# A change to a kernel

A Trainium2 kernel in raw Bass. Each change is traced through the code before it is run; then its result is given, and at the end why.

## The inputs

From the reference program:

~~~python
D_MODEL = 1024
BATCH = 1
SEQ = 256
DEPTH = 2
DEC_BATCH = 1
DEC_SEQ = 512
PAST_LEN = 128
GRID_W = 64
HEAD_DIM = 64
BRANCH_WIDTH = 256
N_BRANCHES = 4
NA_HEADS = 4
NA_KH_MAX = 8
NA_KW = 16
NA_QBLK_W = 16
NA_KBLK_W = NA_QBLK_W + NA_KW
ML_HEADS = 4
ML_CHUNK = 64
ML_N_GATES = 4
CONV_WIDTH = 31
ATT_Q_HEADS = 4
ATT_KV_HEADS = 2
ATT_GROUP = ATT_Q_HEADS // ATT_KV_HEADS
ATT_QBLK = 128
ROPE_THETA = 10000.0
ROPE_AXIS_DIM = HEAD_DIM // 2
MOE_GROUPS = 4
MOE_EXPERTS_PER_GROUP = 4
MOE_N_EXPERTS = MOE_GROUPS * MOE_EXPERTS_PER_GROUP
MOE_TOP_K = 2
MOE_D_EXPERT = 256
NORM_EPS = 1e-6
NEG_INF = -1e30
F32 = jnp.float32
NA_COLS = 3 * NA_HEADS * HEAD_DIM
ML_COLS = 4 * ML_HEADS * HEAD_DIM + ML_N_GATES * ML_HEADS
CONV_COLS = 2 * BRANCH_WIDTH
ATT_COLS = (ATT_Q_HEADS + 2 * ATT_KV_HEADS) * HEAD_DIM
IN_COLS = NA_COLS + ML_COLS + CONV_COLS + ATT_COLS
kernel_name = 'hybrid_bidir_encoder_na_mlstm_conv_gqa_hmoe'
~~~

The reference program's inputs, by name, type and shape:

~~~text
x_prompt: float32 [1, 256, 1024]
x_sample: float32 [1, 512, 1024]
norm_mix_g: float32 [2, 1024]
w_in: float32 [2, 1024, 2832]
na_rpb: float32 [2, 4, 15, 31]
ml_gate_b: float32 [2, 4, 4]
ml_norm_g: float32 [2, 256]
conv_dw_w: float32 [2, 31, 256]
conv_dw_b: float32 [2, 256]
conv_norm_g: float32 [2, 256]
conv_norm_b: float32 [2, 256]
att_q_norm_g: float32 [2, 64]
att_k_norm_g: float32 [2, 64]
w_branch: float32 [2, 4, 256, 1024]
w_gate: float32 [2, 1024, 4096]
b_gate: float32 [2, 4096]
w_out: float32 [2, 1024, 1024]
norm_ffn_g: float32 [2, 1024]
moe_w_group: float32 [2, 1024, 4]
moe_b_group: float32 [2, 4]
moe_w_expert: float32 [2, 1024, 4, 4]
moe_b_expert: float32 [2, 4, 4]
moe_w1: float32 [2, 16, 1024, 256]
moe_w3: float32 [2, 16, 1024, 256]
moe_w2: float32 [2, 16, 256, 1024]
final_norm_g: float32 [1024]
~~~

## The kernel

This version passes the check below. Parts that the changes do not touch are left out, as marked.

~~~python
from contextlib import ExitStack
import numpy as np
import concourse.bass as bass
from concourse import mybir
F32 = mybir.dt.float32
ALU = mybir.AluOpType
ACT = mybir.ActivationFunctionType
AX = mybir.AxisListType
P = 128
D = 1024
KD = D // P
L = 2
GROUPS = [(0, 2), (2, 4)]
T = sum(n for _, n in GROUPS)
TOK = T * P
HALF = TOK // 2
GRID = 64
HD = 64
# ... lines 19 to 23 left out
NBR = 4
NG = 4
NE = 16
DE = 256
TOP = 2
SPARE = 12
assert TOP * TOK // (P + 1) <= SPARE
PER_EXPERT = T
BLOCKS = NE * PER_EXPERT
EPS = 1e-6
NEG = -1e30
CHUNKS = 16
MIX_CHUNKS = 14
CW = KD * 512
UW = KD * 2 * DE
EW = UW + 2 * D
SLOTS = 4
LAST = NE - 1
# ... lines 42 to 44 left out
ATT_UNITS = T * HEADS
ATT_PAIRS = ATT_UNITS // 2
PP_GMIX, PP_GFFN, PP_CW, PP_CB, PP_GB, PP_BG = 0, 8, 16, 78, 80, 81
# ... lines 48 to 55 stand in the diff
    def __call__(self, ins, sem=None):
        sem = self.chain if sem is None else sem
        ins.then_inc(sem, 1)
        self.n[sem.num] = self.n.get(sem.num, 0) + 1
        self.eng.wait_ge(sem, self.n[sem.num])
def tile_group(tile):
    return 0 if tile < GROUPS[0][1] else 1
PROJ_UNITS = {"at": 6, "nv": 6, "mo": 6, "mg": 2}
# ... lines 64 to 69 stand in the diff
    return CHUNK_NAMES.index("mo" if name == "mg" else f"gate{u // 2}" if name == "gate" else name)
def schedule():
    steps, count, at = [], {}, {}
# ... lines 73 to 87 left out
    gates_left = iter([(g, r) for g in range(GATE_PAIRS) for r in range(PRODUCTS)])
# ... lines 89 to 188 left out
    for n, after in ((1, (2, 3)), (1, (4, 5)), (1, ())):
        gate(n)
        for t in after:
# ... lines 192 to 198 stand in the diff
    for kind, i, key in steps:
        units_of[kind] = i + 1
# ... lines 201 to 204 left out
    tt, ts_, stt = nc.vector.tensor_tensor, nc.vector.tensor_scalar, nc.vector.scalar_tensor_tensor
    reduce_, scan, activate = nc.vector.tensor_reduce, nc.vector.tensor_tensor_scan, nc.scalar.activation
    ctx = ExitStack()
    with ctx:
        def sb(name, shape):
            return ctx.enter_context(nc.sbuf_tensor(name, shape, F32))
        def once(name):
            return ctx.enter_context(nc.semaphore(name))
        layer_sems = []
        def sem(name):
            s = ctx.enter_context(nc.semaphore(name))
            layer_sems.append(s.num)
            return s
        x = sb("x", [P, T, D])
        hT = sb("hT", [P, KD, TOK])
        ring = sb("ring", [P, 2, CW])
# ... lines 221 to 225 left out
        consts = sb("consts", [P, C_N])
# ... lines 227 to 231 left out
        dg = sb("dg", [P, 2, 512])
# ... lines 233 to 236 left out
        slots = ctx.enter_context(nc.sbuf_tensor("slots", [P, T * TOP], mybir.dt.uint32))
        table_e = ctx.enter_context(nc.sbuf_tensor("table_e", [P, SPARE + 2], mybir.dt.int32))
        table_b = ctx.enter_context(nc.sbuf_tensor("table_b", [P, SPARE + 1], mybir.dt.int32))
        wr_sb = am_rows[:, 0:KD * (NG + NE)]
        ident = consts[:, C_ID:C_ID + P]
        cos = consts[:, C_COS:C_COS + 384].rearrange("p (t d) -> p t d", t=T)
        sin = consts[:, C_SIN:C_SIN + 384].rearrange("p (t d) -> p t d", t=T)
        win = consts[:, C_WIN:C_WIN + GRID]
        tri = consts[:, C_TRI:C_TRI + 256].rearrange("p (d t) -> p d t", d=2)
        iota = consts[:, C_IOTA:C_IOTA + SPARE]
# ... lines 247 to 252 stand in the diff
        naqk = reg_a[:, 0:4 * TOK].rearrange("p (j t) -> p j t", j=4)
        nav = reg_a[:, 3072:4608].rearrange("p (t c) -> p t c", t=T)
# ... lines 255 to 261 left out
        mT = reg_b[:, 0:KD * TOK].rearrange("p (k t) -> p k t", k=KD)
# ... lines 263 to 268 left out
        def weights_of(name, g):
            w = ring[:, chunk_of(name, g) % 2, :].rearrange("p (k n) -> p k n", k=KD)
# ... lines 271 to 291 left out
        down_slot = [oT_flat[:, UW:EW], ring[:, 0, 0:2 * D], reg_b[:, UW:EW], reg_a[:, 4608 - 2 * D:4608]]
# ... lines 293 to 299 left out
        bg_half = small[:, 320:352]
        rt = small[:, 352:1024]
# ... lines 302 to 311 stand in the diff
        head_in, params_in, gain_row_in = [once("head_in0"), once("head_in1")], once("params_in"), once("gain_row_in")
        gate_out, gates_back, wb_in = ([once(f"{name}{s}") for s in range(2)] for name in ("gate_out", "gates_back", "wb_in"))
        chunk_in = [sem("chunk_in0"), sem("chunk_in1")]
        bias_in_sem, wr_in = sem("bias_in"), sem("wr_in")
        up_in, down_in = [sem(f"up_in{s}") for s in range(SLOTS)], [sem(f"down_in{s}") for s in range(SLOTS)]
# ... lines 317 to 335 left out
        sq_done, var_done, rs_done, rows_scaled = sem("sq_done"), sem("var_done"), sem("rs_done"), sem("rows_scaled")
        wr_done, lg_done, counted, count_mm = sem("wr_done"), sem("lg_done"), sem("counted"), sem("count_mm")
        gated, merged, out_mm, out_ev = sem("gated"), sem("merged"), sem("out_mm"), sem("out_ev")
# ... lines 339 to 344 stand in the diff
        v_exp, hid_done = sem("v_exp"), sem("hid_done")
        down_mm, y_ev, y_out = sem("down_mm"), sem("y_ev"), [sem("y_out0"), sem("y_out1")]
# ... lines 347 to 355 left out
        gain = probT[:, :, :].rearrange("p s c -> p (s c)")
        hb = reg_a[:, 0:2 * D].rearrange("p (s d) -> p s d", s=2)
        gate_cols = mix_squares[:, 0:T * P].rearrange("p (t r) -> p t r", t=T)
        w_top = [rt[:, 144 + T * c:144 + T * (c + 1)] for c in range(TOP)]
        def y_back(t, c):
            if t < 3:
                return oT_flat[:, (TOP * t + c) * D:(TOP * t + c + 1) * D]
            if t == 3:
                return reg_b[:, 3 * D + c * D:3 * D + (c + 1) * D]
            return wide[:, (TOP * (t - 4) + c) * D:(TOP * (t - 4) + c + 1) * D]
        def gather(pool, t, c):
            i = TOP * t + c
            pool.indirect_dma_start(
                out=y_back(t, c), out_offset=None, in_=blocks,
                in_offset=bass.IndirectOffsetOnAxis(ap=slots[:, i:i + 1], axis=0)).then_inc(gathered[t], 16)
        def load_params(sp, layer):
            sp.dma_start(gain, gain_in[layer:layer + 1, :].to_broadcast([P, D])).then_inc(gain_row_in, 16)
            if layer < L:
                sp.dma_start(pp[:, :], pp_in[layer]).then_inc(params_in, 16)
                sp.dma_start(rows[:, :], rows_in[layer:layer + 1, :].to_broadcast([P, R_N])).then_inc(params_in, 16)
        def head_sync(sp, layer):
            if layer == 0:
                tile_of = lambda t: x_prompt[0, t * P:(t + 1) * P, :] if t < 2 else x_sample[0, (t - 2) * P:(t - 1) * P, :]
                sp.dma_start(x[:, 0, :], tile_of(0)).then_inc(x_in[0], 16)
                sp.dma_start(consts[:, 0:P], consts_in[:, 0:P]).then_inc(ident_in, 16)
                sp.dma_start(gain, gain_in[0:1, :].to_broadcast([P, D])).then_inc(gain_row_in, 16)
                sp.dma_start(ring[:, 0, 0:CW // 2], wd[0][:, 0:CW // 2]).then_inc(first_half, 16)
                sp.dma_start(x[:, 1, :], tile_of(1)).then_inc(x_in[1], 16)
                sp.dma_start(ring[:, 0, CW // 2:CW], wd[0][:, CW // 2:CW]).then_inc(head_in[0], 16)
                for t in range(2, T):
                    sp.dma_start(x[:, t, :], tile_of(t)).then_inc(x_in[t], 16)
                sp.dma_start(consts[:, P:C_N], consts_in[:, P:C_N]).then_inc(consts_done, 16)
                sp.dma_start(pp[:, :], pp_in[0]).then_inc(params_in, 16)
                sp.dma_start(rows[:, :], rows_in[0:1, :].to_broadcast([P, R_N])).then_inc(params_in, 16)
                sp.dma_start(ring[:, 1, :], wd[1]).then_inc(head_in[1], 16)
            else:
                for t in range(T):
                    sp.wait_ge(x_new, t + 1)
                    sp.dma_start(x_dram[t * P:(t + 1) * P, :], x[:, t, :]).then_inc(x_saved, 16)
                    if t == 3:
                        sp.dma_start(ring[:, 1, :], wd[layer * CHUNKS + 1]).then_inc(head_in[1], 16)
            sp.dma_start(wide[:, :], bias_in[layer]).then_inc(bias_in_sem, 16)
        def head_tensor(pe, layer):
            w = ring[:, 0, :].rearrange("p (k n) -> p k n", k=KD)
            def turn(t):
# ... lines 401 to 403 left out
                for k in range(KD):
                    mm = nc.tensor.transpose(bank[2 + k // 4][:, (k % 4) * P:(k % 4 + 1) * P],
                                             hb[:, t % 2, k * P:(k + 1) * P], ident)
                mm.then_inc(ht_mm, 1)
            pe.wait_ge(ident_in, 16)
            turn(0)
            for t in range(T):
                for k in range(KD):
# ... lines 412 to 421 left out
                    mm = nc.tensor.matmul(bank[t % 2][:, :], hT[:, k, t * P:(t + 1) * P], w[:, k, :], start=(k == 0),
                                          stop=(k == KD - 1))
                mm.then_inc(proj_mm, 1)
        def head_square(act, layer, t):
            act.wait_ge(x_in[t], 16) if layer == 0 else act.wait_ge(x_new, t + 1)
# ... lines 427 to 455 left out
        def rope(dve, done, part, piece):
# ... lines 457 to 459 left out
            qk, tmp, cols = atr[:, tiles, 0:384], rope_tmp[:, tiles, :], slice(18 + 18 * part, 36 + 18 * part)
# ... lines 461 to 478 left out
        def head_vector(dve, layer):
            done = Tally(dve, v_head)
            def combine(t):
                dve.wait_ge(gathered[t], 16 * TOP * layer)
# ... lines 483 to 485 left out
            def variance(t):
                dve.wait_ge(h_sq, t + 1)
                ts_(msq[:, 8 + t:9 + t], msq[:, t:t + 1], 1.0 / D, EPS, ALU.mult, ALU.add).then_inc(h_var, 1)
            def scale(t):
# ... lines 490 to 494 left out
                to = h_flat[:, t, :] if layer == L else hb[:, t % 2, :]
# ... lines 496 to 523 left out
        def rope_power(pool, part):
            cols = slice(18 + 18 * part, 36 + 18 * part)
            pool.wait_ge(mix_var, 1 + part)
            nc.gpsimd.tensor_tensor(rstd[:, cols], msq[:, cols], nhalf[:, 0:18], ALU.pow).then_inc(mix_rs, 1)
# ... lines 528 to 550 left out
        def load_chunk(sp, layer, c):
            sp.dma_start(ring[:, c % 2, :], wd[layer * CHUNKS + c]).then_inc(chunk_in[c % 2], 16)
        def load_gates(sp, layer, m):
            for s in range(2):
                sp.wait_ge(gate_out[s], 16 * (GATE_PAIRS * layer + 2 * m + 2))
            sp.dma_start(ring[:, m % 2, 0:NBR * TOK].rearrange("p (n t) -> p n t", n=NBR),
                         gate_dram[NBR * m:NBR * (m + 1)].rearrange("n p t -> p n t")).then_inc(gates_back[m % 2], 16)
        def load_branch(sp, layer, c):
            sp.dma_start((wide[:, :], reg_a[:, 0:CW])[c], wb[layer * 2 + c]).then_inc(wb_in[c], 16)
# ... lines 560 to 572 left out
        def mix_tensor(pe, layer):
            def proj(i, name, u):
# ... lines 575 to 579 left out
                for k in range(KD):
                    st = dict(start=(k == 0), stop=(k == KD - 1))
                    n = BW + GATE_ROWS if name == "mo" else 512
                    mm = nc.tensor.matmul(bank[i % 2][:, 0:n], hT[:, k, u * P:(u + 1) * P], w[:, k, 0:n], **st)
                mm.then_inc(proj_mm, 1)
            def gate_rows(i, name, u):
                pe.wait_ge(proj_ev[i % 2], i // 2)
                evicted(pe, at[("proj", "mo", T // 2 * (u + 1) - 1)])
                for t in range(T // 2):
                    mm = nc.tensor.transpose(bank[i % 2][:, t * P:(t + 1) * P], gate_cols[:, T // 2 * u + t, :], ident)
                mm.then_inc(proj_mm, 1)
            def product(i, name, g, r):
# ... lines 592 to 601 left out
                for k in range(4):
                    mm = nc.tensor.matmul(bank[i % 2][:, 0:HALF], w[:, k, :], a[:, k, :], start=(k == 0 and r in (0, 1, 3)),
                                          stop=(k == 3), skip_group_check=True)
                mm.then_inc(proj_mm, 1)
# ... lines 606 to 620 left out
            def ptrans(i, name, tile, hp):
                n = GROUPS[tile_group(tile)][1]
                for s in range(2):
# ... lines 624 to 626 left out
                    for k in range(n):
                        mm = nc.tensor.transpose(pt_bank[s][:, k * P:(k + 1) * P], prob[:, s, k * P:(k + 1) * P], ident)
                    mm.then_inc(pt_mm, 1)
            def attend(i, name, tile, hp):
# ... lines 631 to 636 left out
                for k in range(n):
                    for s in range(2):
                        v = (atr[:, first + k, 384 + HD * s:384 + HD * (s + 1)] if name == "at"
                             else nav[:, first + k, P * hp + HD * s:P * hp + HD * (s + 1)])
                        mm = nc.tensor.matmul(bank[7][HD * s:HD * (s + 1), 0:P], v, probT[:, s, k * P:(k + 1) * P],
                                              start=(k == 0), stop=(k == n - 1))
                mm.then_inc(pv_mm, 1)
            def turn(i, name, t):
# ... lines 645 to 669 left out
                for j, part in enumerate(parts):
                    mm = nc.tensor.transpose(turn_bank(name, t)[:, j * P:(j + 1) * P], part, ident)
                mm.then_inc(turn_mm, 1)
# ... lines 673 to 696 left out
            def ml(i, g, hp, s):
# ... lines 698 to 703 left out
                for d in range(2):
                    for t in range(n):
                        js = range(t + 1) if d == 0 else range(t, n)
                        for j in js:
                            o = (first + j) * HEADS * (HD + 1) + (2 * hp + s) * (HD + 1)
                            mm = nc.tensor.matmul(ml_bank[s][d][:, P * t:P * (t + 1)], mlw(g, s, d, j, t * P, (t + 1) * P),
                                                  mlv_flat[:, o:o + P], start=(j == js[0]), stop=(j == js[-1]))
                mm.then_inc(mlpv_mm, 1)
# ... lines 712 to 721 left out
        def mix_scalar(act):
# ... lines 723 to 747 left out
            def product(i, name, g, r):
# ... lines 749 to 762 left out
                def store(n):
                    if name == "cv":
                        return
                    slot = (g + n) % 2
                    act.dma_start(gate_dram[2 * g + n], gbuf[:, slot, :]).then_inc(gate_out[slot], 16)
# ... lines 768 to 847 left out
        def mix_vector(dve, layer):
# ... lines 849 to 859 left out
            def product(i, name, g, r):
                b, scale = bank[i % 2][:, 0:HALF], scale_of(name, g)
                if r in (1, 4, 5):
                    dve.wait_ge(proj_mm, i + 1)
                    n, hf, held = {1: (0, 0, i - 1), 4: (1, 1, i - 1), 5: (1, 0, i - 3)}[r]
# ... lines 865 to 931 left out
            def bias(i):
# ... lines 933 to 955 left out
            def decay(i, g, hp, s):
                n = GROUPS[g][1]
                S = n * P
                blocks = lambda a: a.rearrange("p (j c) -> p j c", c=P)
# ... lines 960 to 1069 left out
        def mix_sync(sp, layer):
            sp.wait_ge(ht_ev, 2 * T)
            for c in range(2, MIX_CHUNKS):
# ... lines 1073 to 1075 left out
                    for s in range(2):
                        sp.wait_ge(gate_out[s], 16 * (GATE_PAIRS * layer + stores))
                load_chunk(sp, layer, c)
# ... lines 1079 to 1084 stand in the diff
            load_branch(sp, layer, 0)
        def tail(layer):
            flat = hT[:, :, :].rearrange("p a b -> p (a b)")
            h_rows = [reg_a[:, 2 * D + c * D:3 * D + c * D] for c in range(2)]
            h_rows += [ring[:, 1, c * D:(c + 1) * D] for c in range(4)]
            x_in = [flat[:, s * D:(s + 1) * D] for s in range(2)]
            xT = [flat[:, (2 + s) * D:(3 + s) * D].rearrange("p (k c) -> p k c", k=KD) for s in range(2)]
            y_sb = [flat[:, (4 + s) * D:(5 + s) * D] for s in range(2)]
            up_w = [up_slot[s].rearrange("p (k n) -> p k n", k=KD) for s in range(SLOTS)]
            down_w = [down_slot[s].rearrange("p (k n) -> p k n", k=2) for s in range(SLOTS)]
            hidb = [prob[:, s, 0:DE] for s in range(2)]
            thb = [prob[:, s, DE:2 * DE] for s in range(2)]
            hidT = [hidb[s].rearrange("p (k c) -> p k c", k=2) for s in range(2)]
            block_rows = blocks.rearrange("(b p) d -> b p d", p=P)
            s_last, t_last = LAST % 2, LAST % SLOTS
            units = [(m, n, hf) for m in range(KD) for n in range(NBR) for hf in range(2)]
# ... lines 1101 to 1103 left out
            b11, b21, b12, b22, out_t2, out_t1, out_t4 = (
                a.rearrange("p (k n) -> p k n", k=4)
                for a in (wide[:, 0:2 * D], wide[:, 2 * D:4 * D], flat[:, 0:2 * D], flat[:, 2 * D:4 * D], flat[:, 4 * D:6 * D],
                          ring[:, 0, 0:2 * D], ring[:, 0, 2 * D:4 * D]))
# ... lines 1108 to 1110 left out
            tile_order = [0, 3, 1, 4, 2, 5]
            out_bank = (0, 1, 0, 2, 1, 0, 3)
            out_adds = ((0, 0, 0), (1, 0, 0), (2, 0, 1), (3, 0, 1), (4, 0, 1), (4, 1, 1), (5, 1, 1), (5, 1, 0), (6, 1, 0))
            ADDS = len(out_adds)
# ... lines 1115 to 1120 stand in the diff
            lg = rt[:, 0:120].rearrange("p (t e) -> p t e", t=T)
            gmax, gsum, top1, top2, w1, w2, ex = (col(120 + 6 * i) for i in range(7))
# ... lines 1123 to 1126 left out
            chosen = part(0, 192).rearrange("p (t c e) -> p t c e", t=T, c=TOP)
            both = part(192, 96).rearrange("p (t e) -> p t e", t=T)
            so_far = part(288, 112).rearrange("p (t e) -> p t e", t=T + 1)
            where, sel = part(400, NE), part(416, TOP * NE).rearrange("p (c e) -> p c e", c=TOP)
            slot_f = part(448, T * TOP).rearrange("p (t c) -> p t c", c=TOP)
            spare, spare_sum = part(464, NE), part(480, NE)
            below = part(496, SPARE * NE).rearrange("p (j e) -> p j e", j=SPARE)
            start_f, expert_f, block_f = part(704, SPARE), part(720, SPARE + 2), part(736, SPARE + 1)
            def load_up(sp, e, slot):
                sp.dma_start(up_slot[slot], we[layer * NE + e][:, 0:UW]).then_inc(up_in[slot], 16)
            def load_down(sp, e, slot):
                sp.dma_start(down_slot[slot], we[layer * NE + e][:, UW:EW]).then_inc(down_in[slot], 16)
            def load_out(sp, c):
                sp.dma_start((wide[:, :], flat[:, 0:CW])[c], wd[layer * CHUNKS + MIX_CHUNKS + c]).then_inc(out_in[c], 16)
            def tail_sync(sp):
                load_gates(sp, layer, 1)
                load_branch(sp, layer, 1)
                sp.dma_start(wr_sb, wr[layer]).then_inc(wr_in, 16)
                sp.dma_start(gain_row, ffn_in[layer:layer + 1, :].to_broadcast([P, D])).then_inc(ffn_row_in, 16)
                if layer:
                    sp.dma_start(x[:, :, :], x_dram.rearrange("(t p) d -> p t d", p=P)).then_inc(x_back, 16)
                else:
                    sp.dma_start(x[:, 0:2, :], x_prompt.rearrange("b (t p) d -> p (b t) d", p=P)).then_inc(x_back, 16)
                    sp.dma_start(x[:, 2:6, :], x_sample.rearrange("b (t p) d -> p (b t) d", p=P)).then_inc(x_back, 16)
                load_out(sp, 1)
                for m in range(2, KD):
                    sp.wait_ge(gated, 8 * (m - 1))
# ... lines 1154 to 1164 stand in the diff
                    sp.wait_ge(up_mm, b - SLOTS + 1)
                    load_up(sp, b, b % SLOTS)
                    sp.wait_ge(down_mm, b - SLOTS + 1)
                    load_down(sp, b, b % SLOTS)
                sp.wait_ge(down_mm, LAST - SLOTS + 1)
                sp.wait_ge(xt_mm, LAST - 1)
# ... lines 1171 to 1173 left out
                with sp.Fori(0, trips) as i:
                    e = sp.value_load(table_e[0:1, bass.ds(i, 1)], min_val=0, max_val=NE - 1)
                    row = sp.value_load(table_b[0:1, bass.ds(i, 1)], min_val=0, max_val=BLOCKS - 1)
                    sp.dma_start(x_in[s_last], block_rows[bass.ds(row, 1)].rearrange("a p d -> (a p) d")
                                 ).then_inc(more_in, 16)
                    mine = we[bass.ds(layer * NE + e, 1)].rearrange("a p n -> (a p) n")
# ... lines 1180 to 1182 left out
                    sp.dma_start(block_rows[bass.ds(row, 1)].rearrange("a p d -> (a p) d"), y_sb[s_last]
# ... lines 1184 to 1186 left out
            def tail_tensor(pe):
                for q, (m, n, hf) in enumerate(units):
                    pe.wait_ge(wb_in[m // 4], 16 * (layer + 1))
                    if q >= 8:
                        pe.wait_ge(gated, q - 7)
                    for k in range(2):
                        mm = nc.tensor.matmul(bank[q % 8][:, 0:HALF],
# ... lines 1194 to 1202 stand in the diff
                        elif r in (2, 4, 5):
                            pe.wait_ge(out_ev, ADDS * p + {2: 1, 4: 2, 5: 3}[r])
                        elif r == 6 and p:
                            pe.wait_ge(out_ev, ADDS * p)
# ... lines 1207 to 1213 stand in the diff
                        mm = nc.tensor.matmul(bank[out_bank[r]][:, :], a[:, k, p * P:(p + 1) * P], w[:, k, :],
                                              start=(k == 0 and r not in (2, 5)), stop=(k == 3), skip_group_check=True)
                    if ks[-1] == 3:
                        mm.then_inc(out_mm, 1)
                def turn_row(i):
                    t = tile_order[i]
# ... lines 1220 to 1223 left out
                    for k in range(KD):
                        mm = nc.tensor.transpose(bank[4 + k // 4][:, (k % 4) * P:(k % 4 + 1) * P],
                                                 x[:, t, k * P:(k + 1) * P], ident)
                    mm.then_inc(row_mm, 1)
                def route(t):
# ... lines 1229 to 1233 left out
                    for k in range(KD):
                        mm = nc.tensor.matmul(bank[6][:, 0:NG + NE], rowT[t % 2][:, k, :], wr_k[:, k, :],
                                              start=(k == 0), stop=(k == KD - 1))
                    mm.then_inc(route_mm, 1)
                def rank(i):
                    pe.wait_ge(assigned, i + 1)
                    if i:
# ... lines 1241 to 1246 stand in the diff
                    if p:
                        rank(2 * p - 2)
# ... lines 1249 to 1261 left out
                    route(2 * p)
                    out(p, 6, range(4))
# ... lines 1264 to 1284 stand in the diff
                    return mm
                def up(b):
                    s, slot = b % 2, b % SLOTS
                    pe.wait_ge(xt_ev, b + 1)
# ... lines 1289 to 1295 stand in the diff
                    pe.wait_ge(down_in[slot], 16 * (b // SLOTS) + 16)
                    if b:
                        pe.wait_ge(y_ev, b)
                        pe.wait_ge(y_ev_act, b)
                    for c in range(2):
                        for k in range(2):
                            mm = nc.tensor.matmul(bank[4 + c][:, :], hidT[s][:, k, :],
# ... lines 1303 to 1313 stand in the diff
                    if b + 2 < LAST:
                        turn_in(b + 2)
                    down(b)
                with pe.Fori(0, trips) as i:
                    pe.wait_ge(more_in, i * 48 + 48)
                    for k in range(KD):
                        mm = nc.tensor.transpose(bank[2 + k // 4][:, (k % 4) * P:(k % 4 + 1) * P],
                                                 x_in[s_last][:, k * P:(k + 1) * P], ident)
                    mm.then_inc(more_xt, 1)
                    pe.wait_ge(more_xt_ev, i * 2 + 2)
                    up_products(s_last, t_last).then_inc(more_up, 1)
                    pe.wait_ge(more_hid, i + 1)
                    pe.wait_ge(y_ev, LAST)
                    pe.wait_ge(y_ev_act, LAST)
                    for c in range(2):
                        for k in range(2):
                            mm = nc.tensor.matmul(bank[4 + c][:, :], hidT[s_last][:, k, :],
                                                  down_w[t_last][:, k, c * 512:(c + 1) * 512],
                                                  start=(k == 0), stop=(k == 1))
                    mm.then_inc(more_down, 1)
            def tail_scalar(act):
# ... lines 1335 to 1352 left out
                             ACT.Copy).then_inc(done, 1)
                def load_rows(b):
# ... lines 1355 to 1374 stand in the diff
                        gate_hid(b + 1)
                    if b + 2 < LAST:
                        turn_in(b + 2)
# ... lines 1378 to 1383 left out
                    act.dma_start(block_rows[PER_EXPERT * b], y_sb[s]).then_inc(y_out[s], 16)
                    if b == LAST - 2 and layer + 1 < L:
                        act.dma_start(ring[:, 0, :], wd[(layer + 1) * CHUNKS]).then_inc(head_in[0], 16)
                with act.Fori(0, trips) as i:
# ... lines 1388 to 1390 left out
                    activate(thb[s_last], bank[s_last][:, 0:DE], ACT.Tanh, scale=0.5).then_inc(more_th, 1)
                    act.wait_ge(more_down, i + 1)
                    activate(y_sb[s_last][:, 512:1024], bank[5][:, :], ACT.Copy).then_inc(more_y, 1)
            def tail_gpsimd(pool):
# ... lines 1395 to 1406 stand in the diff
                                            ).then_inc(rs_done, 1)
                    if n:
                        scatter(n - 1)
                scatter(T - 1)
                for s in range(2):
                    pool.wait_ge(y_out[s], 16 * ((LAST + 1 - s) // 2))
# ... lines 1413 to 1418 left out
            def tail_vector(dve):
                done = Tally(dve, v_tail)
                dve.wait_ge(rows_init, 16 * NE)
                dve.wait_ge(wr_in, 16)
                done(tt(wr_k, wr_k, pp[:, PP_GFFN:PP_GFFN + KD].unsqueeze(2).to_broadcast([P, KD, NG + NE]), ALU.mult),
                     wr_done)
                def weights_sum(n, k):
                    to, a, b, op = ((b12, b22, b12, ALU.subtract), (out_t2, b12, b11, ALU.add),
                                    (out_t1, b22, out_t2, ALU.subtract), (out_t4, b21, out_t2, ALU.subtract))[n]
                    dve.wait_ge(out_in[0 if n % 2 else 1], 16)
                    done(tt(to[:, k, :], a[:, k, :], b[:, k, :], op), out_t_done)
                for q, (m, n, hf) in enumerate(units):
                    dve.wait_ge(gates_back[m % 2], 16 * (KD // 2 * layer + m // 2 + 1))
                    dve.wait_ge(branch_mm, q + 1)
                    gate = ring[:, m % 2, n * TOK + hf * HALF:n * TOK + (hf + 1) * HALF]
                    to, tmp = mT[:, m, half[hf]], dg[:, 0, 0:HALF]
# ... lines 1435 to 1442 stand in the diff
                    done(tt(o_of[n], a, b, op), halves_done)
                halves(0)
# ... lines 1445 to 1448 left out
                def add_out(p, *which):
                    for n in which:
                        r, second, c = out_adds[n]
                        dve.wait_ge(out_mm, PRODUCTS * p + r + 1)
                        xs = x[:, p + T // 2 * second, c * 512:(c + 1) * 512]
                        done(stt(xs, bank[out_bank[r]][:, :], 0.5, xs, ALU.mult, ALU.add), out_ev)
                def variance(i):
                    t = tile_order[i]
                    dve.wait_ge(sq_done, i + 1)
                    ts_(msq[:, 8 + t:9 + t], msq[:, t:t + 1], 1.0 / D, EPS, ALU.mult, ALU.add).then_inc(var_done, 1)
                def rows_of(i):
                    t = tile_order[i]
# ... lines 1461 to 1466 left out
                    stt(h_rows[t], x[:, t, :], rstd[:, t:t + 1], gain_row, ALU.mult, ALU.mult
                        ).then_inc(rows_scaled, 1)
# ... lines 1469 to 1472 left out
                def choose(i):
# ... lines 1474 to 1477 left out
                    gl, el = lg[:, t, 0:NG], lg[:, t, NG:NG + NE]
# ... lines 1479 to 1481 left out
                    done(ts_(group_cut, in_group, -NEG, NEG, ALU.mult, ALU.add))
# ... lines 1483 to 1485 left out
                    first_of(el_cut, NE, best_1, chosen[:, t, 0, :])
                    done(stt(masked_e, chosen[:, t, 0, :], 2.0 * NEG, el_cut, ALU.mult, ALU.add))
                    done(reduce_(best_2, masked_e, AX.X, ALU.max))
                    first_of(masked_e, NE, best_2, chosen[:, t, 1, :])
                    done(tt(both[:, t, :], chosen[:, t, 0, :], chosen[:, t, 1, :], ALU.add), assigned)
                def place(i):
                    t = tile_order[i]
                    done(tt(so_far[:, i + 1, :], so_far[:, i, :], both[:, t, :], ALU.add), counted)
                    dve.wait_ge(rank_mm, i + 1)
                    done(tt(where, bank[7][:, 0:NE], first_row, ALU.add))
                    done(tt(sel, chosen[:, t, :, :], where.unsqueeze(1).to_broadcast([P, TOP, NE]), ALU.mult))
# ... lines 1497 to 1502 stand in the diff
                        variance(2 * p - 1)
                        rows_of(2 * p - 1)
# ... lines 1505 to 1508 left out
                    else:
                        add_out(p, 0)
                        halves(3)
                        add_out(p, 1)
                        halves(2)
                        add_out(p, 2)
                        for k in range(4):
                            weights_sum(3, k)
                    add_out(p, *range(2 if p else 3, 6))
                    variance(2 * p)
# ... lines 1519 to 1531 left out
                done(ts_(w1, ex, 1.0, 2.0, ALU.add, ALU.mult))
# ... lines 1533 to 1555 left out
                def hidden(b):
                    s = b % 2
                    dve.wait_ge(th_done, b + 1)
                    stt(thb[s], thb[s], 1.0, bank[s][:, 0:DE], ALU.add, ALU.mult).then_inc(v_exp, 1)
# ... lines 1560 to 1562 left out
                    tt(hidb[s], bank[s][:, DE:2 * DE], thb[s], ALU.mult).then_inc(hid_done, 1)
# ... lines 1564 to 1573 left out
                dve.wait_ge(y_out[s_last], 16 * (LAST // 2))
                with dve.Fori(0, trips) as i:
# ... lines 1576 to 1579 left out
                    stt(thb[s_last], thb[s_last], 1.0, bank[s_last][:, 0:DE], ALU.add, ALU.mult).then_inc(more_v, 1)
                    dve.wait_ge(more_v, i + 1)
                    tt(hidb[s_last], bank[s_last][:, DE:2 * DE], thb[s_last], ALU.mult).then_inc(more_hid, 1)
# ... lines 1583 to 1637 left out
        for layer in range(L + 1):
# ... lines 1639 to 1642 left out
def constants():
    c = np.zeros((P, C_N), np.float32)
    c[:, C_ID:C_ID + P] = np.eye(P)
    p = np.arange(P)
    inv = np.float32(10000.0) ** (-np.arange(0, HD // 2, 2, dtype=np.float32) / np.float32(HD // 2))
    for tile in range(T):
        tok = (tile - GROUPS[tile_group(tile)][0]) * P + p
        pos = np.stack([tok // GRID, tok % GRID], -1).astype(np.float32)
        ang = (pos[:, :, None] * inv.astype(np.float32)).astype(np.float32)
        cos, sin = np.cos(ang), np.sin(ang)
        c[:, C_COS + HD * tile:C_COS + HD * (tile + 1)] = np.concatenate([cos, cos], -1).reshape(P, HD)
        c[:, C_SIN + HD * tile:C_SIN + HD * (tile + 1)] = np.concatenate([-sin, sin], -1).reshape(P, HD)
    q, k = (p % GRID)[:, None], np.arange(GRID)[None]
    start = np.clip(q - 8, 0, GRID - 16)
    c[:, C_WIN:C_WIN + GRID] = np.where((k >= start) & (k < start + 16), 0.0, NEG)
    s, t = p[:, None], p[None]
    c[:, C_TRI:C_TRI + P] = np.where(s > t, -NEG, 0.0)
    c[:, C_TRI + P:C_TRI + 2 * P] = np.where(s < t, -NEG, 0.0)
    c[:, C_IOTA:C_IOTA + SPARE] = np.arange(SPARE)
# ... lines 1662 to 1667 stand in the diff
    w = a["w_in"]
    na, ml, gt, cv, at = 0, 768, 768 + 1024, 768 + 1040, 768 + 1040 + 512
    last = np.zeros((L, D, 512), w.dtype)
    last[:, :, 0:BW] = w[:, :, ml + 768:ml + 1024]
    pp = np.zeros((L, P, PP_N), w.dtype)
    for row, src in ((0, 0), (64, 4), (32, 8), (96, 12)):
        last[:, :, BW + row // 8:BW + row // 8 + 4] = w[:, :, gt + src:gt + src + 4]
        pp[:, row:row + 4, PP_GB] = a["ml_gate_b"].reshape(L, 16)[:, src:src + 4]
    gate = a["w_gate"].reshape(L, D, NBR, KD, P)
    att_q = w[:, :, at:at + BW].reshape(L, D, 2, 2, HD).transpose(0, 1, 3, 2, 4).reshape(L, D, BW)
    chunks = {"cv": w[:, :, cv:cv + 512], "at": np.concatenate([att_q, w[:, :, at + BW:at + 512]], 2),
              "na": w[:, :, na:na + 512], "ml": w[:, :, ml:ml + 512], "mo": last,
              "nv": np.concatenate([w[:, :, na + 512:na + 768], w[:, :, ml + 512:ml + 768]], 2)}
    chunks |= {f"gate{m}": gate[:, :, :, m].reshape(L, D, 512) for m in range(KD)}
    chunks |= {f"out{c}": a["w_out"][:, :, c * 512:(c + 1) * 512] for c in range(2)}
    wd = np.stack([kp(chunks[name]) for name in CHUNK_NAMES], 1).reshape(L * CHUNKS, P, CW)
    branch = a["w_branch"].copy()
    branch[:, 3] = branch[:, 3].reshape(L, 2, 2, HD, D).transpose(0, 2, 1, 3, 4).reshape(L, BW, D)
    wb = branch.reshape(L, NBR, 2, P, 2, 512).transpose(0, 4, 3, 1, 2, 5).reshape(L * 2, P, CW)
    w13 = np.concatenate([a["moe_w1"], a["moe_w3"]], 3).reshape(L * NE, D, 2 * DE)
    w2 = a["moe_w2"].reshape(L * NE, 2, P, D).transpose(0, 2, 1, 3).reshape(L * NE, P, 2 * D)
    we = np.concatenate([kp(w13), w2], 2)
    wr = kp(np.concatenate([a["moe_w_group"], a["moe_w_expert"].reshape(L, D, NE)], 2))
    turned = lambda v, n: v.reshape(L, n, P).transpose(0, 2, 1)
    pp[:, :, PP_GMIX:PP_GMIX + KD] = turned(a["norm_mix_g"], KD)
    pp[:, :, PP_GFFN:PP_GFFN + KD] = turned(a["norm_ffn_g"], KD)
    pp[:, :, PP_CW:PP_CW + 2 * TAPS] = a["conv_dw_w"].reshape(L, TAPS, 2, P).transpose(0, 3, 2, 1).reshape(L, P, -1)
    pp[:, :, PP_CB:PP_CB + 2] = turned(a["conv_dw_b"], 2)
    pp[:, :, PP_BG:PP_BG + 32] = a["b_gate"].reshape(L, NBR, KD, P).transpose(0, 3, 2, 1).reshape(L, P, 32)
    rows = np.concatenate([np.tile(a["att_q_norm_g"], (1, HEADS)), np.tile(a["att_k_norm_g"], (1, 2)), a["ml_norm_g"],
                           a["conv_norm_g"], a["conv_norm_b"], a["moe_b_group"],
                           a["moe_b_expert"].reshape(L, NE)], 1)
    c = np.arange(GRID)
    off = np.clip(c[None, :] - c[:, None] + 15, 0, 30)
    side = np.arange(2)[:, None]
    r = np.clip(np.arange(16)[None] - side, 0, 14)
# ... lines 1704 to 1710 stand in the diff
    nc = bacc.Bacc("TRN2", target_bir_lowering=False, num_devices=1)
    arrays, args = {}, []
    for name, a in laid_out({k: np.asarray(v) for k, v in inputs.items()}).items():
        a = np.ascontiguousarray(a)
        arrays[f"in_{name}"] = a
        args.append(nc.dram_tensor(f"in_{name}", a.shape, mybir.dt.from_np(a.dtype), kind="ExternalInput").ap())
    args.append(nc.dram_tensor("gate_dram", (KD * NBR, P, TOK), F32, kind="Internal").ap())
    args.append(nc.dram_tensor("blocks", (BLOCKS * P, D), F32, kind="Internal").ap())
    args.append(nc.dram_tensor("x_dram", (TOK, D), F32, kind="Internal").ap())
    outs = {"y_prompt": (1, 256, D), "y_sample": (1, 512, D)}
    for name, shape in outs.items():
        args.append(nc.dram_tensor(name, shape, F32, kind="ExternalOutput").ap())
    program(nc, *args)
    r = run_bass_kernel_spmd(nc, [arrays], core_ids=[0])
    return tuple(r.results[0][name] for name in outs)
~~~

## The check

Each version is built for the chip and then run in the instruction-level simulator with its race detector on. The run must end, and the outputs must be finite and agree with the reference within bounds. A version can fail by a data race, a semaphore race, a deadlock, NaN or inf, wrong values, a read of memory that it has not written, or a refusal by the build. The simulator fills memory that was never written with NaN and refuses most reads of bytes that still belong to an earlier tile.

## Change 1, to the kernel above

~~~diff
--- before.py
+++ after.py
@@ -48,8 +48,8 @@
 PP_N = 113
 R_ATT, R_ML, R_CG, R_CB, R_MOE = 0, 384, 640, 896, 1152
 R_N = 1172
-C_ID, C_COS, C_SIN, C_WIN, C_TRI, C_IOTA, C_ROW, C_BEFORE, C_BACK = 0, 128, 512, 896, 960, 1216, 1228, 1244, 1372
-C_N = 1388
+C_ID, C_COS, C_SIN, C_WIN, C_TRI, C_IOTA, C_ROW, C_BEFORE, C_BACK, C_SLOT = 0, 128, 512, 896, 960, 1216, 1228, 1244, 1372, 1388
+C_N = 1516
 class Tally:
     def __init__(self, eng, chain):
         self.eng, self.chain, self.n = eng, chain, {}
@@ -64,6 +64,7 @@
 PAIRED = ("cv", "gate", "ml", "na")
 GATE_PAIRS = KD * NBR // 2
 PRODUCTS = 7
+FROM_BLOCKS = T - 2
 CHUNK_NAMES = ["at", "cv", "gate0", "gate1", "gate2", "ml", "na", "mo", "nv", "gate3", "gate4", "gate5", "gate6",
                "gate7", "out0", "out1"]
 def chunk_of(name, u, r=0):
@@ -192,7 +193,7 @@
             add("turn", "ml", t)
     assert next(gates_left, None) is None
     return steps, at, paired
-def program(nc, x_prompt, x_sample, wd, wb, we, wr, pp_in, rows_in, gain_in, bias_in, ffn_in, consts_in, gate_dram, blocks, x_dram, y_prompt, y_sample):
+def program(nc, x_prompt, x_sample, wd, wb, we, wr, pp_in, rows_in, gain_in, bias_in, ffn_in, consts_in, zeros_in, gate_dram, blocks, x_dram, y_prompt, y_sample):
     steps, at, paired = schedule()
     groups = {key: q for q, key in enumerate(paired)}
     units_of = {}
@@ -247,6 +248,7 @@
         first_row = consts[:, C_ROW:C_ROW + NE]
         back_16 = consts[:, C_BACK:C_BACK + NE]
         before = consts[:, C_BEFORE:C_BEFORE + P]
+        slot_no = consts[:, C_SLOT:C_SLOT + P]
         cvag = reg_a[:, 0:4 * TOK].rearrange("p (j t) -> p j t", j=4)
         cvy = reg_a[:, 0:2 * CONV_OUT].rearrange("p (j t) -> p j t", j=2)
         cvz = reg_a[:, 3072:4608].rearrange("p (t c) -> p t c", t=T)
@@ -302,10 +304,10 @@
         bank = [ctx.enter_context(nc.psum_tensor(f"bank{i}", [P, 512], F32)) for i in range(8)]
         pt_bank = [bank[6], bank[2]]
         ml_bank = [[bank[6], bank[7]], [bank[4], bank[5]]]
-        rows_init = once("rows_init")
+        rows_init, zeros_out = once("rows_init"), once("zeros_out")
         h_flat = hT[:, :, :].rearrange("p a b -> p (a b)").rearrange("p (t d) -> p t d", t=T)
         expert_rows = blocks.rearrange("(e t p) d -> e p t d", t=PER_EXPERT, p=P)
-        scattered, gathered = once("scattered"), [once(f"gathered{t}") for t in range(T)]
+        scattered, scattered_first, gathered = once("scattered"), once("scattered_first"), [once(f"gathered{t}") for t in range(T)]
         setup_done, stored = once("setup_done"), once("stored")
         x_in, ident_in, consts_done = [once(f"x_in{t}") for t in range(T)], once("ident_in"), once("consts_in")
         first_half = once("first_half")
@@ -339,6 +341,7 @@
         halves_done, out_t_done = sem("halves_done"), sem("out_t_done")
         route_mm, route_diff, route_exp, assigned = (
             sem("route_mm"), sem("route_diff"), sem("route_exp"), sem("assigned"))
+        onehot_done = sem("onehot_done")
         rank_mm, slots_done, table_done, ffn_row_in = sem("rank_mm"), sem("slots_done"), sem("table_done"), sem("ffn_row")
         block_in = [sem("block_in0"), sem("block_in1")]
         xt_mm, xt_ev, up_mm, th_done = sem("xt_mm"), sem("xt_ev"), sem("up_mm"), sem("th_done")
@@ -1079,6 +1082,8 @@
                 if layer == 0:
                     for e in range(2 * (c - 2), min(2 * (c - 1), NE)):
                         sp.dma_start(expert_rows[e], h_flat).then_inc(rows_init, 16)
+            sp.wait_ge(rows_init, 16 * NE)
+            sp.dma_start(blocks[0:P, :], zeros_in).then_inc(zeros_out, 16)
             sp.wait_ge(proj_mm, last_proj[MIX_CHUNKS - 2] + 1)
             load_gates(sp, layer, 0)
             sp.wait_ge(mlpv_mm, units_of["ml"])
@@ -1115,6 +1120,7 @@
             squares = prob[:, :, :].rearrange("p s c -> p (s c)")
             gain_row = probT[:, :, :].rearrange("p s c -> p (s c)")
             wr_k = wr_sb.rearrange("p (k n) -> p k n", k=KD)
+            onehot = [dg[:, 0, n * P:(n + 1) * P] for n in range(2)]
             rowT = [a.rearrange("p (k c) -> p k c", k=KD)
                     for a in (gbuf[:, :, :].rearrange("p s t -> p (s t)")[:, 0:D], reg_a[:, D:2 * D])]
             col = lambda o: rt[:, o:o + T]
@@ -1154,11 +1160,16 @@
                     load_gates(sp, layer, m)
                     if m == 5:
                         load_out(sp, 0)
+                sp.wait_ge(out_mm, PRODUCTS * T // 2 - 1)
+                load_up(sp, 0, 0)
+                sp.wait_ge(scattered_first, 16 * TOP * FROM_BLOCKS * (layer + 1))
+                sp.dma_start(x_in[0], block_rows[0]).then_inc(block_in[0], 16)
+                load_down(sp, 0, 0)
                 sp.wait_ge(out_mm, PRODUCTS * T // 2)
-                load_up(sp, 0, 0)
-                load_down(sp, 0, 0)
-                sp.wait_ge(block_in[0], 16)
-                for b in range(1, SLOTS):
+                load_up(sp, 1, 1)
+                load_down(sp, 1, 1)
+                sp.wait_ge(block_in[1], 16)
+                for b in range(2, SLOTS):
                     load_up(sp, b, b)
                     load_down(sp, b, b)
                 for b in range(SLOTS, LAST):
@@ -1194,9 +1205,11 @@
                                               wb_sb[m // 4][:, n, k, (m % 4) * P:(m % 4 + 1) * P],
                                               oT[:, 2 * n + k, half[hf]], start=(k == 0), stop=(k == 1))
                     mm.then_inc(branch_mm, 1)
-                pe.wait_ge(merged, 2 * KD)
                 def out(p, r, ks):
                     if ks[0] == 0:
+                        if p == 0 and r < 2:
+                            pe.wait_ge(merged, (KD, 2 * KD)[r])
+                            pe.wait_ge(gated, len(units) - 7)
                         pe.wait_ge(out_in[1 if r == 3 else 0], 16)
                         if r == 0 and p:
                             pe.wait_ge(out_ev, ADDS * p - 1)
@@ -1207,7 +1220,7 @@
                         if 2 <= r < 6:
                             pe.wait_ge(halves_done, {2: 2, 3: 3, 4: 3, 5: 4}[r])
                         if r in (2, 4, 5, 6):
-                            pe.wait_ge(out_t_done, {2: 8, 4: 12, 5: 8, 6: 16}[r])
+                            pe.wait_ge(out_t_done, {2: 12, 4: 12, 5: 4, 6: 16}[r])
                     w, a = ((b11, m_of[0][0]), (b21, m_of[0][1]), (out_t2, o_of[1]), (b22, o_of[3]), (out_t1, o_of[0]),
                             (b12, o_of[2]), (out_t4, m_of[1][1]))[r]
                     for k in ks:
@@ -1241,6 +1254,20 @@
                         nc.tensor.matmul(bank[7][:, 0:NE], every, so_far[:, i, :], start=True, stop=False)
                     nc.tensor.matmul(bank[7][:, 0:NE], before, both[:, tile_order[i], :], start=(i == 0), stop=True
                                      ).then_inc(rank_mm, 1)
+                def turn_first():
+                    pe.wait_ge(block_in[0], 16)
+                    for k in range(KD):
+                        nc.tensor.transpose(bank[2 + k // 4][:, (k % 4) * P:(k % 4 + 1) * P],
+                                            x_in[0][:, k * P:(k + 1) * P], ident)
+                def add_rows(i):
+                    pe.wait_ge(onehot_done, i - FROM_BLOCKS + 1)
+                    pe.wait_ge(rows_scaled, i + 1)
+                    for k in range(KD):
+                        mm = nc.tensor.matmul(bank[2 + k // 4][:, (k % 4) * P:(k % 4 + 1) * P],
+                                              h_rows[tile_order[i]][:, k * P:(k + 1) * P], onehot[i - FROM_BLOCKS],
+                                              start=False, stop=True, skip_group_check=True)
+                    if i == T - 1:
+                        mm.then_inc(xt_mm, 1)
                 every = ones[:, 0:1].to_broadcast([P, P])
                 for p in range(T // 2):
                     out(p, 0, range(0, 2))
@@ -1264,21 +1291,23 @@
                 turn_row(T - 1)
                 rank(T - 2)
                 route(T - 1)
+                turn_first()
+                add_rows(T - 2)
                 rank(T - 1)
+                add_rows(T - 1)
                 pe.wait_ge(counted, T)
                 nc.tensor.matmul(bank[6][:, 0:NE], every, so_far[:, T, :], start=True, stop=True
                                  ).then_inc(count_mm, 1)
                 def turn_in(b):
                     s = b % 2
                     pe.wait_ge(block_in[s], 16 * (b // 2) + 16)
-                    if b:
-                        pe.wait_ge(xt_ev, b)
+                    pe.wait_ge(xt_ev, b)
                     for k in range(KD):
                         mm = nc.tensor.transpose(bank[2 + k // 4][:, (k % 4) * P:(k % 4 + 1) * P],
                                                  x_in[s][:, k * P:(k + 1) * P], ident)
                     mm.then_inc(xt_mm, 1)
-                def up_products(s, slot):
-                    for j in range(2 * DE // P):
+                def up_products(s, slot, cols=range(2 * DE // P)):
+                    for j in cols:
                         for k in range(KD):
                             mm = nc.tensor.matmul(bank[s][:, j * P:(j + 1) * P], up_w[slot][:, k, j * P:(j + 1) * P],
                                                   xT[s][:, k, :], start=(k == 0), stop=(k == KD - 1))
@@ -1289,7 +1318,12 @@
                     if b >= 2:
                         pe.wait_ge(hid_done, b - 1)
                     pe.wait_ge(up_in[slot], 16 * (b // SLOTS) + 16)
-                    up_products(s, slot).then_inc(up_mm, 1)
+                    if b == 0:
+                        up_products(s, slot, range(0, 3))
+                        turn_in(1)
+                        up_products(s, slot, range(3, 4)).then_inc(up_mm, 1)
+                    else:
+                        up_products(s, slot).then_inc(up_mm, 1)
                 def down(b):
                     s, slot = b % 2, b % SLOTS
                     pe.wait_ge(hid_done, b + 1)
@@ -1303,11 +1337,9 @@
                                                   down_w[slot][:, k, c * 512:(c + 1) * 512],
                                                   start=(k == 0), stop=(k == 1))
                     mm.then_inc(down_mm, 1)
+                up(0)
                 pe.wait_ge(table_done, 1)
                 trips = pe.value_load(table_e[0:1, SPARE + 1:SPARE + 2], min_val=1, max_val=SPARE + 1)
-                turn_in(0)
-                up(0)
-                turn_in(1)
                 for b in range(LAST):
                     if b + 1 < LAST:
                         up(b + 1)
@@ -1355,20 +1387,20 @@
                     act.dma_start(x_in[b % 2], block_rows[PER_EXPERT * b]).then_inc(block_in[b % 2], 16)
                 def turn_in(b):
                     act.wait_ge(xt_mm, b + 1)
-                    if b + 2 < LAST:
+                    if 0 < b < LAST - 2:
                         load_rows(b + 2)
                     evict_x(b % 2, xt_ev)
                 def gate_hid(b):
                     act.wait_ge(up_mm, b + 1)
                     activate(thb[b % 2], bank[b % 2][:, 0:DE], ACT.Tanh, scale=0.5).then_inc(th_done, 1)
-                act.wait_ge(scattered, layer * (16 * T * TOP) + 16 * T * TOP)
-                load_rows(0)
+                act.wait_ge(scattered, 16 * TOP * (T - FROM_BLOCKS) * (layer + 1))
                 load_rows(1)
+                turn_in(0)
+                load_rows(2)
                 act.wait_ge(table_done, 1)
                 trips = act.value_load(table_e[0:1, SPARE + 1:SPARE + 2], min_val=1, max_val=SPARE + 1)
-                turn_in(0)
+                turn_in(1)
                 gate_hid(0)
-                turn_in(1)
                 for b in range(LAST):
                     s = b % 2
                     if b + 1 < LAST:
@@ -1395,12 +1427,15 @@
                 def scatter(n):
                     t = tile_order[n]
                     pool.wait_ge(slots_done, n + 1)
+                    if n == FROM_BLOCKS:
+                        pool.wait_ge(block_in[0], 16)
                     for c in range(TOP):
                         i = TOP * t + c
                         pool.indirect_dma_start(
                             out=blocks, out_offset=bass.IndirectOffsetOnAxis(ap=slots[:, i:i + 1], axis=0),
-                            in_=h_rows[t], in_offset=None).then_inc(scattered, 16)
+                            in_=h_rows[t], in_offset=None).then_inc(scattered_first if n < FROM_BLOCKS else scattered, 16)
                 pool.wait_ge(rows_init, 16 * NE)
+                pool.wait_ge(zeros_out, 16 * (layer + 1))
                 for n, t in enumerate(tile_order):
                     pool.wait_ge(var_done, n + 1)
                     nc.gpsimd.tensor_tensor(rstd[:, t:t + 1], msq[:, 8 + t:9 + t], nhalf[:, 0:1], ALU.pow
@@ -1435,8 +1470,9 @@
                     done(stt(tmp if n else to, gate, 1.0, bank[q % 8][:, 0:HALF], ALU.add, ALU.mult), gated)
                     if n:
                         done(tt(to, to, tmp, ALU.add), merged if n == NBR - 1 else None)
-                    if hf == 1 and 5 <= m < 8:
-                        weights_sum(m - 5, n)
+                    if hf == 1 and m in (2, 6):
+                        for j in (0,) if m == 2 else (1, 2):
+                            weights_sum(j, n)
                 def halves(n):
                     a, b, op = ((m_of[1][0], m_of[1][1], ALU.add), (o_of[0], m_of[0][0], ALU.subtract),
                                 (m_of[0][0], m_of[1][0], ALU.subtract), (m_of[0][1], o_of[1], ALU.subtract))[n]
@@ -1497,6 +1533,10 @@
                     done(reduce_(slot_f[:, t, :], sel, AX.X, ALU.add))
                     dve.wait_ge(rows_scaled, i + 1)
                     done(nc.vector.tensor_copy(slots[:, TOP * t:TOP * (t + 1)], slot_f[:, t, :]), slots_done)
+                    if i >= FROM_BLOCKS:
+                        to = onehot[i - FROM_BLOCKS]
+                        done(ts_(to, slot_no, slot_f[:, t, 0:1], None, ALU.is_equal))
+                        done(stt(to, slot_no, slot_f[:, t, 1:2], to, ALU.is_equal, ALU.add), onehot_done)
                 for p in range(T // 2):
                     if p:
                         place(2 * p - 2)
@@ -1662,6 +1702,7 @@
     c[:, C_ROW:C_ROW + NE] = P * PER_EXPERT * np.arange(NE)
     c[:, C_BACK:C_BACK + NE] = np.arange(NE) - NE
     c[:, C_BEFORE:C_BEFORE + P] = p[:, None] < p[None]
+    c[:, C_SLOT:C_SLOT + P] = p[None]
     return c
 def laid_out(a):
     kp = lambda w: np.moveaxis(w.reshape(w.shape[0], KD, P, -1), 1, 2).reshape(w.shape[0], P, -1)
@@ -1704,7 +1745,7 @@
     bias = a["na_rpb"][:, :, r[:, :, None, None], off[None, None]]
     bias = bias.transpose(0, 2, 4, 1, 3, 5).reshape(L, P, CW)
     return dict(x_prompt=a["x_prompt"], x_sample=a["x_sample"], wd=wd, wb=wb, we=we, wr=wr, pp=pp, rows=rows,
-                gain=np.concatenate([a["norm_mix_g"], a["final_norm_g"].reshape(1, D)]), bias=bias, ffn=a["norm_ffn_g"], consts=constants())
+                gain=np.concatenate([a["norm_mix_g"], a["final_norm_g"].reshape(1, D)]), bias=bias, ffn=a["norm_ffn_g"], consts=constants(), zeros=np.zeros((P, D), np.float32))
 def kernel(**inputs):
     import concourse.bacc as bacc
     from concourse.bass_utils import run_bass_kernel_spmd
~~~

### Trace

1. The hunks, in order.
- Constants: `C_SLOT` = 1388, `C_N` = 1516; `FROM_BLOCKS` = 4; new argument `zeros_in`; view `slot_no`.
- Semaphores: `zeros_out`, `scattered_first` (never cleared), `onehot_done` (per layer).
- `mix_sync`: zeros go to `blocks[0:P]`.
- `tail`: `onehot` in `dg[:, 0, 0:256]`.
- `tail_sync`: slot 0 and `x_in[0]` load earlier, slot 1 loads after `out_mm` 21, slots 2 and 3 load after `block_in[1]`.
- `tail_tensor`: the `merged` wait is split, the `out_t_done` table changes, `turn_first` and `add_rows` write banks 2 and 3, `up(0)` is split around `turn_in(1)`.
- `tail_scalar`: it waits on the smaller `scattered` count; `load_rows(0)` is removed.
- `tail_gpsimd`: scatter 4 waits for `block_in[0]`, and the counts are split.
- `tail_vector`: `weights_sum` moves to m = 2 and 6; one-hots are built in `place`.
- Host: `C_SLOT` values and `zeros`.

2. Constants. 1388 + 128 = 1516, and every partition holds 0..127. The DMA of `consts[:, P:C_N]` covers them. Growth is 512 bytes per partition; the total cannot be formed.

3. Zeros. At layer 0, `rows_init` gets 16 DMAs (c = 2..9, two each) = 256, and SP waits for `16 * NE` = 256 before the zeros DMA. At layer 1, do the zeros overwrite rows still being gathered? `mix_sync` starts with `sp.wait_ge(ht_ev, 2 * T)`, and those evictions follow `combine(t)`, which waits `gathered[t]`. Closed. Pool waits `zeros_out` at 16, then 32, before its scatters.

4. Scatter counts. n = 0..3 give 4·2·16 = 128 per layer on `scattered_first`; n = 4, 5 give 64 on `scattered`. Does ACT's wait on 64 cover the first four tiles? SP waits 128, loads `x_in[0]`, and raises `block_in[0]`; Pool waits for that before scatter 4. The chain closes without relying on queue order. Could `load_rows(2)` meet Pool's wait for 16? ACT issues it only after scatter 4 and scatter 5. No.

5. Deadlock. SP needs `out_mm` 20 and scatters 0..3. Pool emits the power for n = 5 before scatter 4, so PE's last row does not depend on the stalled scatter. PE's `turn_first` needs `block_in[0]`, whose chain ends in slots 0..3, whose rank products were issued earlier. No cycle.

6. Early output weights. `weights_sum(0, n)` at m = 2 uses `flat[0:4D]`, loaded by `load_out(sp, 1)` before the gate loop. At m = 6, `b11` needs `load_out(sp, 0)`, issued once `gated` is 32. Does `out_t1` in `ring[:, 0, 0:2D]` overwrite gates of m = 6? After branch n, columns below 768(n+1) are consumed, and the write is 512n to 512n+511: for n = 0, 0..511 under 768; for n = 3, 1536..2047 under 3072. Safe.

7. `out_t_done`: 4 after m = 2; at m = 6 sums 1 and 2 alternate: 5, 6, ..., 11, 12. `out_t2` is complete at 11 and r = 2 waits 12. `b12` is complete at 4 and r = 5 waits 4. r = 6 still waits 16.

8. The first product. `merged` rises twice per m, so 8 means m = 0..3. The sums in `halves` fit `m_of[token half][k half]`, though the definition is left out. Bank 0 is last used by q = 56, and `gated` 57 covers its read. r = 1 uses bank 1, last used by q = 57; `merged` 16 follows unit 63. Closed.

9. Early loads. `out_mm` 20 is p = 2, r = 5, the last reader of `b12` at `flat[0:2D]`. `x_in[0]` = `flat[0:D]` may then be written. `down_slot[0]` is `oT_flat[UW:EW]`. Slot 1's down half is `ring[:, 0, 0:2D]`, and `out_mm` 21 ends its readers `out_t1` and `out_t4`. The definition of `up_slot` is left out.

10. One-hots. `slot_f` is fp32, a `[P, 1]` scalar. Rows 0..127 are block 0, so `h_rows.T @ onehot` places a token's row in its column. Tally waits stand between the two DVE ops; PE waits `onehot_done` 1 and 2 and `rows_scaled` 5 and 6. The arithmetic is right, provided that banks 2 and 3 add.

11. Do they add? `turn_first` transposes four chunks into each bank, then `add_rows` uses `start=False`. The Trainium skill says `first_mm` clears the bits of the whole 2 KiB bank on the quadrants written, and an fp32 transpose sets its own. If each transpose carries that flag, only the last 128 columns keep their bits, and `add_rows(T - 2)` overwrites the other three chunks. The transpose's default flag is not printed, so this is a possible wrong value.

12. Who still reads `h_rows` when slots 2 and 3 load? `h_rows[2..5]` are `ring[:, 1, 0:D]` to `ring[:, 1, 3D:4D]`. `tile_order[4]` = 2 and `tile_order[5]` = 5. Formerly only the scatters and their predecessors mattered; `add_rows` is a new PE reader.

13. Tile 2: `add_rows(T - 2)` comes before `rank(T - 1)`. DVE's `place(5)` waits `rank_mm` 6 and then gives `slots_done` 6, so scatter 5 follows. The Trainium skill says matmuls complete in program order. This reader is ordered.

14. Tile 5: `add_rows(T - 1)` comes after `rank(T - 1)` and waits `onehot_done` 2, which DVE raises after `slots_done` 6. Meanwhile `slots_done` 6 → scatter 5 → `scattered` 64 → ACT `load_rows(1)` → `block_in[1]` 16 → SP `load_up(sp, 3, 3)`. No link of that chain contains `xt_mm` 1. ACT waits for `xt_mm` only after issuing `load_rows(1)`, and SP's later wait for `up_mm` is too late.

15. Does a first-round slot cover `ring[:, 1, 3D:4D]`? An up slot needs 4096 columns. The down slots point to `oT_flat[0:UW]` for 0 and `reg_b[0:UW]` for 2. For 1 and 3, `reg_a` has 4608 columns with 2560..4607 taken by down 3, `ring[:, 0]` is half taken, and `hT` holds x, xT and y. Of the printed buffers, `wide` and `ring[:, 1, :]` fit the two. The line is unseen, but the fit is strong. If ring 1 is slot 1, its load after `out_mm` 21 is even earlier and also meets the scatters.

16. `up(0)`: three column products, then `turn_in(1)` waits `block_in[1]` 16 and `xt_ev` 1, both supplied by ACT before its table wait. Banks 0 and 2/3 differ. ACT's `load_rows` now covers 1, 2, 3..14, and SP covers 0. No block is missed and no cycle appears.

17. Weighing. The slot load over `ring[:, 1, 3D:4D]` against PE's read of `h_rows[5]` has no ordering edge in the printed code, and a race detector would meet it during layer 0. The bank-bit question would show only in the output comparison. Both rest on one unprinted fact; the placement of slots is the better supported. The forecast is a data race, with wrong values as the runner-up.

Verdict before the run: it fails with a data race (chance of passing: 27 in 100).

### Result

The version failed with a data race.

~~~text
RaceCondition: Single-core race (core 0)
WRITE(ring) without proper synchronization with prior op READ(ring) which is PE instruction #1722, but this WRITE is only synchronized with PE instructions through #1721. The current op is SDMA packets on HWDGE queue of SP (qSPDynamicHW) engines 0,1,2,3,4,5,6,7,8,9,10,11,12,13,14,15 (#67 on engine 0).
Prior Instruction I-6367 :  PE Matmult wait:S[rows_scaled]>=6 out=[dt.float32@bank2_set:[[512, 128], [1, 128]]] in=[dt.float32@dg_set+128:[[1024, 128], [1, 128]], dt.float32@ring_set+7168:[[8192, 128], [1, 128]]] start_tensor_calc=False stop_tensor_calc=True tile_size=(128, 128) tile_position=(0, 0) 
Current Instruction I-5620 :  SP DMACopy out=[dt.float32@ring_set+4096:[[8192, 128], [1, 4096]]] in=[dt.float32@in_we_set+2359296:[[6144, 128], [1, 4096]]] queue=qSPDynamicHW mode=Copy oob_is_err=True cce_op=AluOpType.bypass single_packet=False ant_dge_precooked=True  update:S[up_in3]+=16
~~~

## Trying a fix

Step 14 found this race. The write to `ring_set+4096`, `up_in3`, is `load_up(sp, 3, 3)`; the read at `ring_set+7168` with `dg_set+128` and `rows_scaled` 6 is `add_rows(T - 1)` on `h_rows[5]`. SP must also wait for `xt_mm` 1, while keeping `block_in[1]` for the scatters.

~~~diff
--- before.py
+++ after.py
@@ -1170,4 +1170,5 @@
                 load_down(sp, 1, 1)
                 sp.wait_ge(block_in[1], 16)
+                sp.wait_ge(xt_mm, 1)
                 for b in range(2, SLOTS):
                     load_up(sp, b, b)
~~~

`xt_mm` 1 rises on the last `add_rows(T - 1)` product, so every PE read of `h_rows[2]` and `h_rows[5]` precedes the slot 2 and 3 loads. PE reaches it without those loads, and increment 2 follows 1 on PE, so neither a deadlock nor a semaphore race appears. The remaining risk is step 11: if `transpose` clears the bank's bits, three of four chunks lose their gathered rows and values go wrong. Chance of passing: 77 in 100.

The patched version gave wrong values.

~~~text
output 0 (1, 256, 1024): relative error 1.185e-01 (under 2e-2 is asked for); farthest at (0, 32, 465): -1.3298765420913696 for 0.1302478015422821
output 1 (1, 512, 1024): relative error 8.349e-02 (under 2e-2 is asked for); farthest at (0, 439, 1014): 0.7671043872833252 for -0.7703948616981506
~~~

### A second try, on top of the first

The race of the first try is gone, and wrong values that it hid now show. The message gives only errors, so the fault comes from the code; it is likely step 11's. `turn_first` puts four transposes into each of banks 2 and 3, and `add_rows` adds with `start=False`. By the Trainium skill, a product with the first flag clears the written bits of its whole bank on the quadrants it writes, so if each `transpose` carries it, only the fourth chunk keeps its bits. `add_rows(T - 2)` then overwrites the other three chunks: block 0 loses the rows loaded from `blocks` for six of eight chunks. Step 10's one-hot arithmetic holds, as do the counts of step 7. The repair must open each bank once: `turn_first` becomes products with `ident`, `start` set only where `k % 4 == 0`. The other chunks then find clear bits, overwrite and set them, and both `add_rows` calls add.

~~~diff
--- before.py
+++ after.py
@@ -1259,6 +1259,7 @@
                     pe.wait_ge(block_in[0], 16)
                     for k in range(KD):
-                        nc.tensor.transpose(bank[2 + k // 4][:, (k % 4) * P:(k % 4 + 1) * P],
-                                            x_in[0][:, k * P:(k + 1) * P], ident)
+                        nc.tensor.matmul(bank[2 + k // 4][:, (k % 4) * P:(k % 4 + 1) * P],
+                                         x_in[0][:, k * P:(k + 1) * P], ident, start=(k % 4 == 0),
+                                         stop=False, skip_group_check=True)
                 def add_rows(i):
                     pe.wait_ge(onehot_done, i - FROM_BLOCKS + 1)
~~~

A product of `x_in[0]` with `ident` gives the same transposed rows, and the columns, banks, reads and waits stay as they were, so no new race or deadlock is expected. Chunks 1 to 3 of a bank overwrite because chunk 0 cleared the bits. The risks are that the default flag of `transpose`, which is not printed, was not the cause, or that a left-out line holds another value fault. Chance of passing: 84 in 100.

The patched version passed the check.

The run bears out the second cause: between wrong values and a pass only `turn_first` changed. It does not show whether each `transpose` left its own bits set after clearing its bank's; the try called its account only likely, because the flag of `transpose` is not printed. Both patches cure their faults. The first orders slightly more than `h_rows` needs: slot 2's loads wait for `xt_mm` as well. The patched version was not run on a chip.

## Why change 1 failed

The first rule comes from the message: a write needs an ordering edge after the earlier read. Before the change only scatters read `h_rows` that late, and the wait for `block_in[0]`, whose load followed all scatters, covered them. The new PE reader `add_rows(T - 1)` has no link to its successor `block_in[1]`.

The second fault lay behind it. A product without the first flag adds only where the written bit is set, and one with the flag clears the bits of its whole bank on the 32-partition quadrants it writes. While sums over several column ranges of one bank on the same quadrants are open at once, `start` may therefore stand only on the first product there. Before the change nothing was added onto these transposes, so their bits did not matter.

A chip could be harmed: expert weights could replace rows still being read. A DMA is held back by semaphore waits of the issuing sequencer, and none here covers this read. How often the overlap occurs is not measured.

The trace in hindsight. The forecast was right. Step 14 decided the race, by following the chain to `load_up(sp, 3, 3)` without finding `xt_mm` 1.

Step 15 inferred the slot from buffers because the `up_slot` line is left out. The message settles it as slot 3, so its "If ring 1 is slot 1" branch falls away.

Step 9 is false in "its readers `out_t1` and `out_t4`": slot 1's down half is `ring[:, 0, 0:2 * D]`, which holds `out_t1`; `out_t4` lies in `ring[:, 0, 2 * D:4 * D]`. Nothing follows from it.

Step 11's doubt was justified, and step 17's runner-up, wrong values, was a real second fault that the race hid. Step 10's proviso, "provided that banks 2 and 3 add", did not hold until the patched version opened each bank with one `start`.

To carry over. When a change gives a buffer a new reader on another engine, check that each later DMA into that buffer is ordered, directly or through a chain of waits, after that reader's last instruction; a wait that only covers an older reader or work issued before the new one is not enough. When a change adds products onto what already stands in a PSUM bank, check that the written bits of every column range are still set when the adding starts.
